# A change to a kernel

A Trainium2 kernel in Tile for eight cores. Each change is traced through the code before it is run; then its result is given, and at the end why.

## The inputs

From the reference program:

~~~python
D_MODEL = 1024
BATCH = 1
SEQ = 2048
DEPTH = 1
SSM_WIDTH = D_MODEL // 2
SSM_GROUP = 16
SSM_GROUPS = SSM_WIDTH // SSM_GROUP
SSM_STATE = 64
SB_HEAD_DIM = 64
SB_WIDTH = D_MODEL // 2
SB_HEADS = SB_WIDTH // SB_HEAD_DIM
MIX_WIDTH = SSM_WIDTH + SB_WIDTH
IN_WIDTH = SSM_WIDTH + 3 * SB_WIDTH
Q_BLOCK = 128
MEM_LEN = 256
XA_HEADS = 4
XA_HEAD_DIM = 128
XA_WIDTH = XA_HEADS * XA_HEAD_DIM
D_FF = 4 * D_MODEL
NORM_EPS = 1e-6
DT_MIN = 1e-3
DT_MAX = 1e-1
kernel_name = "hymba_s5_stickbreaking_block"
~~~

The reference program's inputs, by name, type and shape, before any split over the cores:

~~~text
x: bfloat16 [1, 2048, 1024]
mem: bfloat16 [1, 256, 1024]
g_mix: bfloat16 [1, 1024]
w_in: bfloat16 [1, 1024, 2048]
ssm_a_re: bfloat16 [1, 32, 64]
ssm_a_im: bfloat16 [1, 32, 64]
ssm_log_dt: bfloat16 [1, 32]
ssm_b_re: bfloat16 [1, 32, 64, 16]
ssm_b_im: bfloat16 [1, 32, 64, 16]
ssm_c_re: bfloat16 [1, 32, 16, 64]
ssm_c_im: bfloat16 [1, 32, 16, 64]
ssm_d: bfloat16 [1, 512]
ssm_w_glu: bfloat16 [1, 512, 512]
sb_g_q: bfloat16 [1, 64]
sb_g_k: bfloat16 [1, 64]
g_out_ssm: bfloat16 [1, 512]
g_out_sb: bfloat16 [1, 512]
w_out: bfloat16 [1, 1024, 1024]
g_xa: bfloat16 [1, 1024]
g_mem: bfloat16 [1, 1024]
xa_w_q: bfloat16 [1, 1024, 512]
xa_w_kv: bfloat16 [1, 1024, 1024]
xa_g_q: bfloat16 [1, 128]
xa_g_k: bfloat16 [1, 128]
xa_w_o: bfloat16 [1, 512, 1024]
g_mlp: bfloat16 [1, 1024]
w_up: bfloat16 [1, 1024, 4096]
w_down: bfloat16 [1, 4096, 1024]
~~~

## The kernel

This version passes the check below. Parts that the changes do not touch are left out, as marked.

~~~python
import numpy as np
import ml_dtypes
import concourse.bass as bass
from concourse import mybir
F32 = mybir.dt.float32
F16 = mybir.dt.float16
I32 = mybir.dt.int32
BF16 = mybir.dt.bfloat16
AF = mybir.ActivationFunctionType
OP = mybir.AluOpType
AX = mybir.AxisListType
P = 128
R = 8
GROUPS = [list(range(8))]
EPS = 1e-6
BSCALE = 32.0
MAGIC = 12582912.0
NRING = 19
TWO_PI = 6.283185307179586
def input_shard_spec():
    eight = ("core_a", "core_b", "hbm")
    return {
# ... lines 23 to 32 left out
def bc(ap, n):
    return ap.unsqueeze(2).broadcast_to([ap.shape[0], ap.shape[1], n])
def kernel(tc, ins, outs):
    nc = tc.nc
    out = outs[0]
    V, A, G, T, S = nc.vector, nc.scalar, nc.gpsimd, nc.tensor, nc.sync
# ... lines 39 to 41 left out
    with es:
        sb = es.enter_context(tc.tile_pool(name="sb", bufs=1))
        wk = es.enter_context(tc.tile_pool(name="wk", bufs=2))
        ps = es.enter_context(tc.tile_pool(name="ps", bufs=2, space=bass.MemoryType.PSUM))
        es.enter_context(tc.manual_schedule())
        def big(name):
            return ps.tile([P, 2, 512], F32, name=name, tag="big", bufs=2)
        def ring(name):
            return sb.tile([P, 4096], BF16, name=name, tag="ring", bufs=NRING)
        def k2(name, shape=(P, 1024), dt=F16):
            return wk.tile(list(shape), dt, name=name, tag="k2", bufs=3)
        def k1(name, shape=(P, 512), dt=F16):
            return wk.tile(list(shape), dt, name=name, tag="k1", bufs=2)
        def bank(name, tag="s", dt=F32):
            return ps.tile([P, 512 if dt == F32 else 1024], dt, name=name, tag=tag, bufs=2)
# ... lines 57 to 62 left out
        NP_ = 17
        NPH = NP_ + 256
# ... lines 65 to 67 left out
        kidx_d = nc.inline_tensor(np.concatenate([np.tile(ks, (P, 1)), sgn], axis=1).astype(np.float32), "kidx")
        x_sb = [sb.tile([P, 1024], BF16, name=f"x{t}") for t in range(2)]
        for t in range(2):
            S.dma_start(x_sb[t][:], ins["x"][0, bass.ds(pid * P + 1024 * t, P), :])
        kc = sb.tile([P, 4 * P], BF16, name="kc")
        small = sb.tile([P, 2048], BF16, name="small", tag="y2")
        npos = [0]
        def tiny(rows, dt=BF16):
            npos[0] += P
            v = small[0:rows, npos[0] - P:npos[0]]
            return v if dt == BF16 else v.bitcast(dt)
        s5 = sb.tile([P, 2048], F32, name="s5", tag="x2t")
        pos = [0]
        def carve(shape, dt=F32):
            n = int(np.prod(shape))
            w = n if dt == F32 else (n + 1) // 2
            v = s5[:, pos[0]:pos[0] + w]
            pos[0] += w
            if dt != F32:
                v = v.bitcast(dt)[:, 0:n]
            if len(shape) == 2:
                v = v.rearrange("p (a b) -> p a b", a=shape[0])
            elif len(shape) == 3:
                v = v.rearrange("p (a b c) -> p a b c", a=shape[0], b=shape[1])
            return v
        gm, gst, gqs = tiny(8), tiny(26), tiny(2)
# ... lines 94 to 114 left out
        ident = kc[:, 0:P].bitcast(F16)
        triA, triB, negm = (kc[:, i * P:(i + 1) * P] for i in range(1, 4))
        gh = [[ring(f"gh{t}{q}")[:].bitcast(F16).rearrange("p (r k i) -> p r k i", r=8, k=4) for q in range(2)]
              for t in range(2)]
# ... lines 119 to 121 left out
        wrt = ring("wrt")
        wr = wrt[:, 0:2048].rearrange("p (k n) -> p k n", k=8)
        memT = [wrt[:, 2048 + 1024 * t:3072 + 1024 * t].bitcast(F16).rearrange("p (k i) -> p k i", k=8) for t in range(2)]
        S.dma_start(wmine, ins["w_in"][0].rearrange("p (j s c) -> p j s c", j=4, s=8))
        S.dma_start(gst[24:25, :], ins["xa_g_q"][:, :])
        S.dma_start(gst[25:26, :], ins["xa_g_k"][:, :])
        for n, nm in enumerate(("g_xa", "g_mem", "g_mlp")):
            S.dma_start(gst[8 * n:8 * n + 8, :], ins[nm][0, :].rearrange("(k p) -> k p", p=P))
        memt = sb.tile([P, 2, 1024], BF16, name="memt", tag="yT")
        S.dma_start(memt[:], ins["mem"][0].rearrange("(t p) d -> p t d", p=P))
        wkv_d = ins["xa_w_kv"][0].rearrange("(k p) (c n) -> c p k n", p=P, c=2)
        wkv = []
        for c in range(2):
            wkv.append(ring(f"wkv{c}")[:].rearrange("p (k n) -> p k n", k=8))
        S.dma_start(wkv[0], wkv_d[0])
        sxr = ring("sxr")
        tab = ring("tab")[:].bitcast(F32).rearrange("p (a g c) -> p a g c", a=2, g=4)
        misc = ring("misc")
# ... lines 140 to 142 left out
        mg = sb.tile([P, 4096], BF16, name="mg", tag="mg")
# ... lines 144 to 147 left out
        def wo_src(c, hf):
            return ins["w_out"][0, 512 * hf:512 * hf + 512, c * 512:(c + 1) * 512].rearrange("(r p) n -> p r n", p=64)
        for c in range(2):
            wo.append(ring(f"wo{c}")[:].rearrange("p (r n) -> p r n", r=8))
        wq = ring("wq")[:].rearrange("p (k n) -> p k n", k=8)
        wxo = ring("wxo")[:].rearrange("p (h n) -> p h n", h=4)
        wup_d = ins["w_up"][0].rearrange("(k p) (b n) -> b p k n", p=P, n=512)
        wdn_d = ins["w_down"][0].rearrange("(b f p) n -> b p f n", p=P, f=4)
        tin = sb.tile([P, 16], F32, name="tin")
        rr = tin[:, 0:4].rearrange("p (t h) -> p t h", t=2)
        ones = tin[:, 4:5].bitcast(F16)
        scrap = tin[0:1, 6:8].bitcast(F16)
        rx, rx2, ep2, cm = (tin[:, i:i + 2] for i in (8, 10, 12, 14))
        mhalf = sb.tile([P, 4], F32, name="mhalf")
        G.memset(mhalf[:], -0.5)
        def rpow(dst, src, scale, n, pool=True, scr=None, eps=EPS):
            if pool:
                V.tensor_scalar(dst, src, scale, eps, OP.mult, OP.add)
                G.tensor_tensor(dst, dst, mhalf[:, 0:n], OP.pow)
                return
            if scr is None:
                scr = [wk.tile([P, 4], F32, name=nm, tag=nm, bufs=1) for nm in ("nms", "nt")]
            ms, t_ = (v[:, 0:n] for v in scr)
            V.tensor_scalar(ms, src, scale, eps, OP.mult, OP.add)
            V.tensor_scalar(dst.bitcast(I32), ms.bitcast(I32), -0.5, 1597463007.0, OP.mult, OP.add)
            for _ in range(3):
                V.scalar_tensor_tensor(t_, dst, -0.5, dst, OP.mult, OP.mult)
                V.tensor_tensor(t_, t_, ms, OP.mult)
                V.scalar_tensor_tensor(dst, t_, 1.5, dst, OP.add, OP.mult)
        def sumsq(xt, h, ss, on_act):
            if on_act:
                A.activation(h, xt, AF.Square, accum_out=ss)
            else:
                V.tensor_tensor_reduce(h, xt, xt, 1.0, 0.0, OP.mult, OP.add, ss)
        def trans(h, name, gains, dst, tag):
            pt = ps.tile([P, 1024], F16, name="pt_" + name, tag=tag, bufs=2)
            for q in range(2):
                for k in range(4 * q, 4 * q + 4):
                    T.transpose(pt[:, k * P:(k + 1) * P], h[:, k * P:(k + 1) * P], ident)
                V.tensor_tensor(dst[:, 4 * q:4 * q + 4], pt[:, 512 * q:512 * q + 512].rearrange("p (k t) -> p k t", k=4),
                                bc(gains[:, 4 * q:4 * q + 4], P), OP.mult)
        def norm_T(xt, name, gains, dst, rs, tag="s"):
            h = k2("h")
            ss = wk.tile([P, 1], F32, name="ss", tag="ss", bufs=2)
            sumsq(xt, h[:], ss[:], True)
            rpow(rs, ss[:], 1.0 / 1024, 1)
            V.tensor_scalar(h[:], xt, rs, None, OP.mult)
            yield
            trans(h, name, gains, dst, tag)
            yield
        def scaled_T(t, name, gains, dst):
            h, junk = k2("h"), k2("junk")
            V.tensor_scalar(h[:], x2[t], rx[:, t:t + 1], None, OP.mult)
            ss = wk.tile([P, 1], F32, name="ss", tag="ss", bufs=2)
            A.activation(junk[:], x2[t], AF.Square, accum_out=ss[:])
            trans(h, name, gains, dst, "big")
            V.tensor_scalar(ss[:], ss[:], 1.0 / 1024, EPS, OP.mult, OP.add)
            return ss
        def run(*gens):
            gens = list(gens)
            while gens:
                for g_ in list(gens):
                    try:
                        next(g_)
                    except StopIteration:
                        gens.remove(g_)
        def take(g_, n):
            for _ in range(n):
                try:
                    next(g_)
                except StopIteration:
                    return
        def run2(main, n, other):
            for _ in other:
                take(main, n)
            for _ in main:
                pass
        def par(*gens):
            gens = list(gens)
            while gens:
                for g_ in list(gens):
                    try:
                        next(g_)
                    except StopIteration:
                        gens.remove(g_)
                yield
        def chain(*gens):
            for g_ in gens:
                yield from g_
        gm16, gq16, af = tiny(8, F16), tiny(2, F16), k1("af", (8, P), F32)[:]
        i32 = carve([8])[0:8]
        V.tensor_copy(gm16, gm)
        ptg0 = bank("ptg0", dt=F16, tag="o")
        T.transpose(ptg0[:, 0:8], gm16, ident[0:8, 0:8])
        gmT = sb.tile([P, 8], F32, name="gmT")
        V.tensor_copy(gmT[:], ptg0[:, 0:8])
        V.tensor_copy(i32, ident[0:8, 0:8])
        V.tensor_copy(gq16, gqs)
        V.tensor_copy(af, ast)
        hT = [sb.tile([P, 8, P], F16, name=f"hT{t}", tag=f"hT{t}") for t in range(2)]
        nt = [norm_T(x_sb[t][:], f"a{t}", gmT[:], hT[t][:], rx[:, t:t + 1]) for t in range(2)]
        for t in range(2):
            take(nt[t], 1)
        G.tensor_copy(wpk[:, :, 0:2, :], wmine[:, 1:3].rearrange("p j s c -> p s j c"))
        A.copy(wpk[:, :, 2, :], wmine[:, 0])
        A.copy(wpk[:, :, 3, :], wmine[:, 3])
        def exchange(dst, src):
            with tc.collective(replica_groups=GROUPS, shared_outs=[dst], sems=1) as cc:
                (recv,) = cc.sems
                inc = cc.remote_dma_broadcast_einops(dst, src, remote_sem=recv, rearrange="R p S f -> S p R f")
                cc.wait_inc(recv, inc, acquire=[dst])
        pieces = [gh[t][q].rearrange("p r k i -> p r (k i)") for t in range(2) for q in range(2)]
        with tc.collective(replica_groups=GROUPS, shared_outs=[wr] + pieces, sems=5) as cc:
            inc = cc.remote_dma_broadcast_einops(wr, wpk.rearrange("p s a c -> p s (a c)"), remote_sem=cc.sems[4],
                                                 rearrange="R p S f -> S p R f")
            cc.wait_inc(cc.sems[4], inc, acquire=[wr])
            for t in range(2):
                take(nt[t], 1)
                for q in range(2):
                    i = 2 * t + q
# ... lines 268 to 272 left out
        V.tensor_scalar(ep2, rx2, EPS, None, OP.mult)
        pta = bank("pta", tag="o")
        T.transpose(pta[:, 0:8], af, i32)
        ptq0 = bank("ptq0", dt=F16, tag="o")
        T.transpose(ptq0[:, 0:2], gq16, ident[0:2, 0:2])
        gqk = sb.tile([P, 2], F32, name="gqk")
        lam, dt_, ld, rd = carve([2, 4]), carve([4]), carve([2, 4]), carve([4])
        mag = carve([4, NP_])
        ssc = carve([2, 4 * NP_]).rearrange("p a (g k) -> p a g k", g=4)
        ap_ = carve([2, 4 * NP_]).rearrange("p a (g k) -> p a g k", g=4)
        sxf = sxr[:].bitcast(F32)
        BAz = sxr[:, 0:2048].bitcast(F16).rearrange("p (g s n) -> p g s n", g=4, s=8)
        u1, u2 = (sxf[:, 1024 + 512 * i:1536 + 512 * i].rearrange("p (g s c) -> p g s c", g=4, s=8) for i in range(2))
        bb, bA = carve([2, 4, 16]), carve([2, 4, 16])
        t4 = carve([4, 16])
        sm = carve([6, 4])
        phf = ring_sp0.bitcast(F32)
        pf, pr_ = (phf[:, 1024 * i:1024 * i + 1024].rearrange("p (g c) -> p g c", g=4) for i in range(2))
        sinr, cosr = tab[:, 0], tab[:, 1]
        def pw(a, i, lo, n):
            return ap_[:, i, :, lo:lo + n].unsqueeze(3).broadcast_to([P, 4, n, 16])
        def rep(v, n):
            return v.unsqueeze(2).broadcast_to([P, 4, n, 16])
        def kb_(lo, n):
            return kidx[:, lo:lo + n].unsqueeze(1).broadcast_to([P, 4, n])
        def frac(E, f_, r_, lo, n):
            E.tensor_tensor(f_, kb_(lo, n), bc(ld[:, 1], n), OP.mult)
            E.tensor_scalar(r_, f_, MAGIC, MAGIC, OP.add, OP.subtract)
            E.tensor_tensor(f_, f_, r_, OP.subtract)
        def cosine(tc_):
            G.tensor_tensor(tc_, tc_, tc_, OP.mult)
            G.tensor_scalar(tc_, tc_, -2.0, 1.0, OP.mult, OP.add)
        G.memset(BAz, 0.0)
        c16t = carve([2, P], F16)[0:64]
        cf = spr[3].bitcast(F32)
        v1, v2 = (cf[:, 512 * i:512 * i + 512].rearrange("p (g s c) -> p g s c", g=4, s=8) for i in range(2))
        cA = cf[:, 1024:1152].rearrange("p (i g c) -> p i g c", i=2, g=4)
        t4c = cf[:, 1152:1216].rearrange("p (g c) -> p g c", g=4)
        CA = cf[:, 1280:1536].bitcast(F16).rearrange("p (g s c) -> p g s c", g=4, s=8)
        Bz = cf[:, 1536:1792].bitcast(F16).rearrange("p (g n) -> p g n", g=4)
        CAz = misc[:, 0:2048].bitcast(F16).rearrange("p (g s n) -> p g s n", g=4, s=8)
        G.memset(CAz, 0.0)
        G.memset(Bz, 0.0)
        def prep():
            V.tensor_copy(lam, pta[:, 0:8].rearrange("p (a g) -> p a g", a=2))
            A.activation(dt_, ldt, AF.Exp)
            G.tensor_tensor(ld, lam, dt_.unsqueeze(1).broadcast_to([P, 2, 4]), OP.mult)
            G.tensor_scalar(ld[:, 1], ld[:, 1], 1.0 / TWO_PI, None, OP.mult)
            G.tensor_tensor(mag, kb_(0, NP_), bc(ld[:, 0], NP_), OP.mult)
            G.tensor_scalar(rd, ld[:, 1], MAGIC, MAGIC, OP.add, OP.subtract)
            A.activation(mag, mag, AF.Exp)
            G.tensor_tensor(ld[:, 1], ld[:, 1], rd, OP.subtract)
            sfr = k1("sfr", (P, 2, 4, NP_), F32)
            frac(G, sfr[:, 0], sfr[:, 1], 0, NP_)
            A.activation(ssc[:, 0], sfr[:, 0], AF.Sin, scale=TWO_PI * (1 - 1e-7))
            A.activation(ssc[:, 1], sfr[:, 0], AF.Sin, scale=TWO_PI / 2)
            cosine(ssc[:, 1])
            G.tensor_copy(c16t[:, 0, 0:64], cst[:, 0:64])
            G.tensor_scalar(c16t[:, 0, 64:128], cst[:, 64:128], -1.0, None, OP.mult)
            G.tensor_scalar(c16t[:, 1, 0:64], cst[:, 64:128], -1.0, None, OP.mult)
            G.tensor_scalar(c16t[:, 1, 64:128], cst[:, 0:64], -1.0, None, OP.mult)
            G.tensor_copy(b_sb[64:128], b_sb[0:64])
            V.tensor_copy(gqk[:], ptq0[:, 0:2])
            G.tensor_tensor(gqk[:, 0:1], gqk[:, 0:1], gqk[:, 1:2], OP.mult)
            G.tensor_scalar(gqk[:, 0:1], gqk[:, 0:1], 64 ** -0.5, None, OP.mult)
            yield
            frac(V, pf, pr_, NP_, 256)
            A.activation(sinr, pf, AF.Sin, scale=kidx[:, NPH:NPH + 1])
            A.activation(cosr, pf, AF.Sin, scale=TWO_PI / 2)
            cosine(cosr)
            G.tensor_tensor(ap_[:, 0], mag, ssc[:, 1], OP.mult)
            G.tensor_tensor(ap_[:, 1], mag, ssc[:, 0], OP.mult)
# ... lines 345 to 373 left out
            for g in range(4):
                V.tensor_tensor(BAz[:, g, :, 16 * g:16 * g + 16], u1[:, g], u2[:, g], OP.add)
            for g in range(4):
                V.tensor_copy(Bz[:, g].rearrange("p (h n) -> p h n", h=2)[:, :, 16 * g:16 * g + 16],
                              BAz[:, g, 7, 16 * g:16 * g + 16].unsqueeze(1).broadcast_to([P, 2, 16]))
            yield
        prp = prep()
        r1 = sb.tile([P, R, 2, 2, P], F16, name="r1", tag="r1")
        blk = tiny(P)
        G.memset(blk, 0.0)
        for h in range(2):
            G.memset(blk[64 * h:64 * h + 64, 64 * h:64 * h + 64], 1.0 / 64)
        def project(t):
            pjs, sqs = [], []
            v4 = lambda v: v.rearrange("p (r i) -> p r i", r=4)
            for c in range(2):
                r0 = 4 * c
                pj = big(f"pj{t}{c}")
                for a in range(2):
                    for k in range(8):
                        T.matmul(pj[:, a], lhsT=wr[:, k, P * a:P * a + P], rhs=gh[t][k // 4][:, r0:r0 + 4, k % 4, :],
                                 start=(k == 0), stop=(k == 7))
                sq = k1("sq", dt=BF16)
                A.activation(sq[:], pj[:, 0], AF.Square)
                A.copy(r1[64:128, r0:r0 + 4, t, 0, :].rearrange("p r (s c) -> p r c s", s=8),
                       pj[0:64, 1].rearrange("p (r c s) -> p r c s", r=4, s=8))
                A.copy(r1[64:128, r0:r0 + 4, t, 1, :], pj[64:128, 1].rearrange("p (r i) -> p r i", r=4))
                pjs.append(pj)
                sqs.append(sq)
                yield
            pm = bank(f"pm{t}")
            for b in range(8):
                T.matmul(pm[:, 2 * b:2 * b + 2], lhsT=sqs[b // 4][:, P * (b % 4):P * (b % 4) + P], rhs=blk[:, 0:P:64],
                         start=True, stop=True)
            rs = wk.tile([P, 16], F32, name="rs8", tag="s8", bufs=2)
            rh = wk.tile([P, 16], F16, name="rh8", tag="s8h", bufs=1)
            rpow(rs[:], pm[:, 0:16], 1.0, 16, False, scr16)
            V.tensor_copy(rh[:], rs[:])
            yield
            for c in range(2):
                r0 = 4 * c
                pb = bank(f"pb{t}{c}", tag="so"[c])
                for b in range(4):
                    o_ = 8 * c + 2 * b
                    for h in range(2):
                        T.matmul(pb[64 * h:64 * h + 64, P * b:P * b + P], lhsT=rh[:, o_ + h:o_ + h + 1].broadcast_to([P, 64]),
                                 rhs=ident, start=True, stop=True)
                rb = k2("rb", (P, 512), F32)
                A.copy(rb[:], pb[:])
                pj = pjs[c]
                V.tensor_tensor(r1[0:64, r0:r0 + 4, t, 0, :], v4(pj[0:64, 0]), v4(rb[0:64, :]), OP.mult)
                V.scalar_tensor_tensor(r1[0:64, r0:r0 + 4, t, 1, :], v4(pj[64:128, 0]), gqk[64:128, 0:1], v4(rb[64:128, :]),
                                       OP.mult, OP.mult)
            yield
        def c_side():
            ptc = bank("ptc", dt=F16, tag="o")
            for i in range(2):
                T.transpose(ptc[:, i * 64:(i + 1) * 64], c16t[:, i], ident[0:64, 0:64])
            V.tensor_scalar(cA, ptc[:, 0:128].rearrange("p (i g c) -> p i g c", i=2, g=4),
                            1.0 / BSCALE, None, OP.mult)
            G.tensor_tensor(v1, rep(cA[:, 0], 8), pw(ap_, 0, 1, 8), OP.mult)
            G.tensor_tensor(v2, rep(cA[:, 1], 8), pw(ap_, 1, 1, 8), OP.mult)
            for g in range(4):
                G.tensor_tensor(CAz[:, g, :, 16 * g:16 * g + 16], v1[:, g], v2[:, g], OP.add)
            G.tensor_tensor(CA[:, :, 0, :], cA[:, 0], bc(ap_[:, 0, :, 0], 16), OP.mult)
            G.tensor_tensor(t4c, cA[:, 1], bc(ap_[:, 1, :, 0], 16), OP.mult)
            G.tensor_tensor(CA[:, :, 0, :], CA[:, :, 0, :], t4c, OP.add)
            G.tensor_tensor(CA[:, :, 1:8, :], v1[:, :, 0:7], v2[:, :, 0:7], OP.add)
        take(prp, 1)
        mrs = wk.tile([P, 2], F32, name="mrs", tag="rs", bufs=2)
        mh = [k2(f"mh{t}") for t in range(2)]
        for t in range(2):
            ss = wk.tile([P, 1], F32, name="ss", tag="ss", bufs=2)
            sumsq(memt[:, t], mh[t][:], ss[:], True)
            rpow(mrs[:, t:t + 1], ss[:], 1.0 / 1024, 1, False)
            V.tensor_scalar(mh[t][:], memt[:, t], mrs[:, t:t + 1], None, OP.mult)
        g16 = tiny(26, F16)
        V.tensor_copy(g16, gst)
        ptg = bank("ptg", dt=F16, tag="o")
        T.transpose(ptg[:, 0:26], g16, ident[0:26, 0:26])
        gT = sb.tile([P, 26], F32, name="gT")
        V.tensor_copy(gT[:], ptg[:, 0:26])
        V.tensor_tensor(gqk[:, 1:2], gT[:, 24:25], gT[:, 25:26], OP.mult)
        V.tensor_scalar(gqk[:, 1:2], gqk[:, 1:2], 128 ** -0.5, None, OP.mult)
        for t in range(2):
            trans(mh[t], f"m{t}", gT[:, 8:16], memT[t], "s")
        kxT = sb.tile([P, 4, 256], F16, name="kxT")
        vx = sb.tile([P, 2, 512], F16, name="vx")
        def mem_k():
            kns = []
            for t in range(2):
                pk = bank(f"pk{t}", tag="o")
                for k in range(8):
                    T.matmul(pk[:], lhsT=memT[t][:, k], rhs=wkv[0][:, k], start=(k == 0), stop=(k == 7))
                src = pk[:].rearrange("p (h d) -> p h d", h=4)
                sq = k2("sqk", (P, 4, P), F32)
                A.activation(sq[:], src, AF.Square)
                s8 = wk.tile([P, 4], F32, name="s4", tag="s4", bufs=2)
                V.tensor_reduce(s8[:], sq[:], AX.X, OP.add)
                rpow(s8[:], s8[:], 1.0 / 128, 4, False)
                kn = k1("kn", (P, 4, P))
                V.tensor_tensor(kn[:], src, bc(s8[:], P), OP.mult)
                kns.append(kn)
                yield
            pt = bank("ptk", dt=F16, tag="o")
            for t in range(2):
                for h in range(4):
                    T.transpose(pt[:, (4 * t + h) * P:(4 * t + h + 1) * P], kns[t][:, h], ident)
            V.tensor_scalar(kxT[:].rearrange("p h (t m) -> p t h m", t=2), pt[:].rearrange("p (t h m) -> p t h m", t=2, h=4),
                            gqk[:, 1:2], None, OP.mult)
            yield
        def mem_v():
            for t in range(2):
                pv = bank(f"pv{t}", tag="o")
                for k in range(8):
                    T.matmul(pv[:], lhsT=memT[t][:, k], rhs=wkv[1][:, k], start=(k == 0), stop=(k == 7))
                A.copy(vx[:, t], pv[:])
                yield
        def gate(ap):
            S.dma_start(scrap, ap)
        gate(gh[1][1][0:1, 0, 0, 0:4])
        S.dma_start(wkv[1], wkv_d[1])
        S.dma_start(gso[:, 0:64], ins["g_out_ssm"][0, :].rearrange("(k p) -> k p", p=64))
        S.dma_start(gso[:, 64:128], ins["g_out_sb"][0, :].rearrange("(k p) -> k p", p=64))
        for c in range(2):
            for hf in range(2):
                S.dma_start(wo[c][64 * hf:64 * hf + 64], wo_src(c, hf))
        S.dma_start(wglu, ins["ssm_w_glu"][0].rearrange("(r p) n -> p r n", p=64))
        S.dma_start(wq, ins["xa_w_q"][0].rearrange("(k p) n -> p k n", p=P))
        S.dma_start(wxo, ins["xa_w_o"][0].rearrange("(k p) n -> p k n", p=P))
        take(prp, 1)
        run(mem_k())
        take(prp, 1)
        pjs = [project(t) for t in range(2)]
        take(pjs[0], 2)
        run(prp)
        run(pjs[0])
        late_ = {}
        def late_prep():
            c_side()
            go16 = tiny(8, F16)
            V.tensor_copy(go16, gso)
            ptg3 = bank("ptg3", dt=F16, tag="o")
            T.transpose(ptg3[:, 0:8], go16, ident[0:8, 0:8])
            V.tensor_scalar(goT[0:64], ptg3[0:64, 0:8], 0.5, None, OP.mult)
            V.tensor_copy(goT[64:128], ptg3[64:128, 0:8])
            d16 = tiny(1, F16)
            V.tensor_copy(d16, dsk)
            ptd = bank("ptd", dt=F16, tag="o")
            T.transpose(ptd[:, 0:1], d16, ident[0:1, 0:1])
            V.tensor_copy(dT, ptd[:, 0:1])
            yield
            Min = late_["Min"] = sb.tile([P, 4, 4, P], F16, name="Min", tag="y2")
            for hb in range(2):
                ptm = bank("ptm", dt=F16)
                for i in range(8):
                    g, m = 2 * hb + i // 4, i % 4
                    T.transpose(ptm[:, i * P:(i + 1) * P], BAz[:, g, 2 * m:2 * m + 2].rearrange("p s n -> p (s n)"), ident)
                V.tensor_copy(Min[:, 2 * hb:2 * hb + 2], ptm[:].rearrange("p (g m n) -> p g m n", g=2, m=4))
            yield
        goT = sb.tile([P, 8], F32, name="goT")
        dT = carve([1])
        Kt = carve([8, 64], F16)
        def lag_kernels():
            pK = ps.tile([P, 8, 64], F32, name="pK", tag="o", bufs=2)
            for g in range(4):
                T.matmul(pK[:, :, 16 * g:16 * g + 16], lhsT=Bz[:, g], rhs=CA[:, g], start=True, stop=True)
            V.memset(Kt[64:128, 0], 0.0)
            V.tensor_copy(Kt[0:64, 1:8], pK[0:64, 1:8])
            V.tensor_copy(Kt[64:128, 2:8], pK[64:128, 1:7])
            for h in range(2):
                V.scalar_tensor_tensor(Kt[64 * h:64 * h + 64, h], ident[64 * h:64 * h + 64, 64 * h:64 * h + 64],
                                       dT[64 * h:64 * h + 64], pK[64 * h:64 * h + 64, 0], OP.mult, OP.add)
        wup, wdn = [], []
        def load_mlp(n_up, n_dn):
            while len(wup) < n_up:
                b = len(wup)
                wup.append(ring(f"wup{b}")[:].rearrange("p (k n) -> p k n", k=8))
                S.dma_start(wup[b], wup_d[b])
            while len(wdn) < n_dn:
                b = len(wdn)
                wdn.append(ring(f"wdn{b}")[:].rearrange("p (f n) -> p f n", f=4))
                S.dma_start(wdn[b], wdn_d[b])
        vT = r1[64:128, :, :, 1, :]
        def kblk(b):
            return r1[0:64, b % 8, b // 8, 1, :]
        def qblk(c, lo):
            r0 = (4 * c) % 8
            return r1[0:64, r0 + lo:r0 + 4, c // 2, 0, :]
        def spu(c, kb, n=1):
            u = (0, 4, 12, 24)[c] + kb
            u %= 32
            if n == 1:
                return spb[u // 8][:, u % 8]
            return spb[u // 8][:, u % 8:u % 8 + n]
        def soft(c):
            for i in (3, 2, 1, 0):
                kb = 4 * c + i
                pz = big("pz")
                w = 512 - P * i
                T.matmul(pz[:, 0, P * i:512], lhsT=kblk(kb), rhs=qblk(c, i), start=True, stop=True)
                T.matmul(pz[:, 0, P * i:P * i + P], lhsT=ident, rhs=negm, start=False, stop=True,
                         skip_group_check=True)
                A.activation(spu(c, kb)[:, P * i:512], pz[:, 0, P * i:512], AF.Softplus)
                yield
            for kb in range(4 * c - 1, -1, -2):
                pz = big("pz")
                for e in range(2):
                    T.matmul(pz[:, e], lhsT=kblk(kb - 1 + e), rhs=qblk(c, 0), start=True, stop=True)
                A.activation(spu(c, kb - 1, 2), pz[:], AF.Softplus)
                yield
        dvn = misc[:, 3072:4096].bitcast(F16).rearrange("p (b d) -> p b d", b=16)
        def attend(pair):
            st = {c: (bank(f"pS{c}"), bank(f"po{c}", tag="o")) for c in pair}
            late = {}
            def finish(c):
                if c not in late:
                    return
                kb, lo, pr, first = late.pop(c)
                pS, po = st[c]
                if kb > 0:
                    T.matmul(pS[:, lo:512], lhsT=triB, rhs=spu(c, kb)[:, lo:512],
                             start=False, stop=True, skip_group_check=True)
                T.matmul(po[64:128, lo:512], lhsT=dvn[:, kb], rhs=pr[:, lo:512],
                         start=first, stop=True, skip_group_check=True)
            for step in range(4 * pair[1] + 4):
                for c in pair:
                    sl = step - 4 * (pair[1] - c)
                    kb = 4 * c + 3 - sl
                    if sl < 0:
                        continue
                    finish(c)
                    pS, po = st[c]
                    lo = max(0, kb - 4 * c) * P
                    T.matmul(pS[:, lo:512], lhsT=triA, rhs=spu(c, kb)[:, lo:512],
                             start=(sl == 0), stop=True, skip_group_check=True)
                    pr = wk.tile([P, 512], F16, name="pr", tag="pr", bufs=2)
                    A.activation(pr[:, lo:512], pS[:, lo:512], AF.Exp, scale=-1.0)
                    if kb >= 4 * c:
                        V.tensor_tensor(pr[:, lo:lo + P], pr[:, lo:lo + P], triB, OP.mult)
                    late[c] = (kb, lo, pr, sl == 0)
                    yield
            for c in pair:
                finish(c)
            for c in pair:
                t, r0 = c // 2, (4 * c) % 8
                pov = st[c][1][64:128, :].rearrange("p (r i) -> p r i", r=4)
                dst = yT[64:128, r0:r0 + 4, t, :]
                V.tensor_tensor(dst[:, :, 1:P], pov[:, :, 1:P], vT[:, r0:r0 + 4, t, 0:P - 1], OP.add)
                if r0:
                    V.tensor_tensor(dst[:, :, 0], pov[:, :, 0], vT[:, r0 - 1:r0 + 3, t, P - 1], OP.add)
                else:
# ... lines 626 to 628 left out
                    else:
                        V.tensor_tensor(dst[:, 0:1, 0], pov[:, 0:1, 0], vT[:, 7:8, 0, P - 1], OP.add)
                yield
        X = sxf.rearrange("p (a g c) -> p a g c", a=2, g=4)
        Xr, X2 = X[:, 0], X[:, 1]
        U2 = sb.tile([P, 4, 256], F16, name="U2", tag="hT0")
        dvT = mg[:, 0:2048].bitcast(F16)
        dv = dvT[64:128, :].rearrange("p (t r i) -> p t r i", t=2, r=8)
        def per_tile(t):
            for h in range(2):
                V.tensor_copy(U2[64 * h:64 * h + 64].rearrange("p m (t r c) -> p t m r c", t=2, r=8)[:, t],
                              r1[64:128, :, t, 0, :].rearrange("p r (m h c) -> p h m r c", m=4, h=2)[:, h])
            V.tensor_tensor(dv[:, t, :, 1:P], vT[:, :, t, 0:P - 1], vT[:, :, t, 1:P], OP.subtract)
            V.tensor_tensor(dv[:, t, 1:8, 0], vT[:, 0:7, t, P - 1], vT[:, 1:8, t, 0], OP.subtract)
            if t == 0:
                V.tensor_scalar(dv[:, 0, 0:1, 0], vT[:, 0:1, 0, 0], -1.0, None, OP.mult)
            else:
                V.tensor_tensor(dv[:, 1, 0:1, 0], vT[:, 7:8, 0, P - 1], vT[:, 0:1, 1, 0], OP.subtract)
            ptv = bank(f"ptv{t}", dt=F16, tag="o")
            for b in range(8):
                T.transpose(ptv[:, b * 64:(b + 1) * 64], dvT[64:128, (8 * t + b) * P:(8 * t + b + 1) * P],
                            ident[64:128, 64:128])
            V.tensor_copy(dvn[:, 8 * t:8 * t + 8], ptv[:, 0:512].rearrange("p (b d) -> p b d", b=8))
        Sp = misc[:, 2048:3072].bitcast(F16).rearrange("p (g c) -> p g c", g=4)
        def s5_states():
            V.memset(Sp[:, :, 0:1], 0.0)
            for h in range(2):
                px = bank(f"px{h}")
                pxv = px[:].rearrange("p (b c) -> p b c", b=2)
                gs = slice(2 * h, 2 * h + 2)
# ... lines 659 to 664 left out
                V.tensor_tensor(X2[64:128, gs], pxv[0:64], sinr[0:64, gs], OP.mult)
                V.tensor_tensor(Xr[:, gs], Xr[:, gs], X2[:, gs], OP.add)
                for g in range(2 * h, 2 * h + 2):
                    V.tensor_tensor_scan(Xr[:, g], mag[:, g, 8:9].broadcast_to([P, 256]), Xr[:, g], 0.0, OP.mult, OP.add)
                V.tensor_tensor(X2[0:64, gs], Xr[64:128, gs], sinr[64:128, gs], OP.mult)
                V.tensor_tensor(X2[64:128, gs], Xr[0:64, gs], sinr[0:64, gs], OP.mult)
                V.tensor_tensor(Xr[:, gs], Xr[:, gs], cosr[:, gs], OP.mult)
                V.tensor_tensor(Sp[:, gs, 1:256], Xr[:, gs, 0:255], X2[:, gs, 0:255], OP.subtract)
        s0, s1, s2 = soft(0), soft(1), soft(2)
        run(s0)
        take(s1, 2)
        take(pjs[1], 2)
        run(pjs[1])
        take(s1, 2)
        lp = late_prep()
        take(lp, 1)
        per_tile(0)
        run(s1)
        take(lp, 1)
        per_tile(1)
        load_mlp(6, 0)
        sgen = chain(s2)
        take(sgen, 2)
        for _ in s5_states():
            take(sgen, 1)
        run(mem_v())
        run(sgen)
        yT = sb.tile([P, R, 2, P], F16, name="yT", tag="yT")
        pys = {}
        def s5_out():
            for q in range(2):
                py = big(f"py{q}")
                pys[q] = pyv = py[:].rearrange("p a (b c) -> p (a b) c", b=2)
                for s4 in range(4):
                    sp_ = q * 4 + s4
                    for m in range(sp_ // 2 + 1):
                        T.matmul(pyv[0:64, s4], lhsT=Kt[:, sp_ - 2 * m], rhs=U2[:, m], start=(m == 0), stop=False)
                    for g in range(4):
                        T.matmul(pyv[0:64, s4], lhsT=CAz[:, g, sp_], rhs=Sp[:, g], start=False, stop=(g == 3))
                    yield
        lag_kernels()
        at = attend((0, 1))
        take(at, 4)
        for _ in s5_out():
            take(at, 1)
        run(at)
        for q in range(2):
            for s4 in range(4):
# ... lines 713 to 715 left out
        y2 = sb.tile([P, R, 2, P], F16, name="y2", tag="y2")
# ... lines 717 to 719 left out
        x2t = sb.tile([P, 2, 1024], F32, name="x2t", tag="x2t")
# ... lines 721 to 742 left out
        def glu(t):
# ... lines 744 to 751 left out
            pt = ps.tile([P, 1024], F16, name="ptgl", tag="big", bufs=2)
# ... lines 753 to 757 left out
        def xattn(t, pool):
            h2T = sb.tile([P, 8, P], F16, name=f"h2T{t}", tag=f"hT{t}")
# ... lines 760 to 768 left out
            s8 = wk.tile([P, 4], F32, name="s4q", tag="s4", bufs=2)
# ... lines 770 to 775 left out
            pt = ps.tile([P, 1024], F16, name="ptq", tag="big", bufs=2)
# ... lines 777 to 785 left out
            mx = wk.tile([P, 4], F32, name="mx", tag="mx", bufs=2)
            V.tensor_reduce(mx[:], scv, AX.X, OP.max, negate=True)
            pe = k2("pe", (P, 4, 256))
            sm4 = wk.tile([P, 4], F32, name="sm4", tag="sm4", bufs=2)
# ... lines 790 to 797 left out
            pt = ps.tile([P, 1024], F16, name="ptp", tag="big", bufs=2)
# ... lines 799 to 821 left out
        def mlp_norm(t):
            h3T = sb.tile([P, 8, P], F16, name=f"h3T{t}", tag=f"hT{t}")
            act[t] = (sb.tile([P, 32, P], BF16, name=f"act{t}", tag=("r1", "mg")[t]), h3T)
            ss = scaled_T(t, f"f{t}", gT[:, 16:24], h3T)
            V.tensor_scalar(ss[:], ss[:], rx2[:, t:t + 1], None, OP.mult)
            V.reciprocal(cm[:, t:t + 1], ss[:])
            yield
        def mlp_up(t, act_ok):
            a, h3T = act[t]
            for fq in range(8):
                pu = ps.tile([P, 4, P], F32, name="pu", tag="o", bufs=2)
# ... lines 833 to 844 left out
        def mlp_down(t):
            a, _ = act[t]
            for c in range(2):
# ... lines 848 to 853 left out
                of = wk.tile([P, 512], BF16, name="of", tag="pr", bufs=2)
# ... lines 855 to 866 left out
        for _ in s3:
# ... lines 868 to 879 left out
        at = attend((2, 3))
        for _ in c0:
# ... lines 882 to 888 left out
        for _ in mixer_half(1, 1, y2[64:128, :, 1], x2[1], "big"):
            take(m0, 1)
        load_mlp(8, 8)
        for _ in chain(xattn(1, False), mlp_norm(1)):
# ... lines 893 to 897 left out
~~~

## The check

Each version is built for the chip and then run in the instruction-level simulator with its race detector on. The run must end, and the outputs must be finite and agree with the reference within bounds. A version can fail by a data race, a semaphore race, a deadlock, NaN or inf, wrong values, a read of memory that it has not written, or a refusal by the build. The simulator fills memory that was never written with NaN and refuses most reads of bytes that still belong to an earlier tile. Tile gives a tile its slot at its first write; tiles of one tag take their slots in the order in which the code first writes them, while other ready work may be reordered; a deadlock over slots is found when the kernel is built.

## Change 1, to the kernel above

~~~diff
--- before.py
+++ after.py
@@ -160,6 +160,9 @@
         rx, rx2, ep2, cm = (tin[:, i:i + 2] for i in (8, 10, 12, 14))
         mhalf = sb.tile([P, 4], F32, name="mhalf")
         G.memset(mhalf[:], -0.5)
+        sxf = sxr[:].bitcast(F32)
+        BAz = sxr[:, 0:2048].bitcast(F16).rearrange("p (g s n) -> p g s n", g=4, s=8)
+        G.memset(BAz, 0.0)
         def rpow(dst, src, scale, n, pool=True, scr=None, eps=EPS):
             if pool:
                 V.tensor_scalar(dst, src, scale, eps, OP.mult, OP.add)
@@ -170,7 +173,7 @@
             ms, t_ = (v[:, 0:n] for v in scr)
             V.tensor_scalar(ms, src, scale, eps, OP.mult, OP.add)
             V.tensor_scalar(dst.bitcast(I32), ms.bitcast(I32), -0.5, 1597463007.0, OP.mult, OP.add)
-            for _ in range(3):
+            for _ in range(2):
                 V.scalar_tensor_tensor(t_, dst, -0.5, dst, OP.mult, OP.mult)
                 V.tensor_tensor(t_, t_, ms, OP.mult)
                 V.scalar_tensor_tensor(dst, t_, 1.5, dst, OP.add, OP.mult)
@@ -280,8 +283,6 @@
         mag = carve([4, NP_])
         ssc = carve([2, 4 * NP_]).rearrange("p a (g k) -> p a g k", g=4)
         ap_ = carve([2, 4 * NP_]).rearrange("p a (g k) -> p a g k", g=4)
-        sxf = sxr[:].bitcast(F32)
-        BAz = sxr[:, 0:2048].bitcast(F16).rearrange("p (g s n) -> p g s n", g=4, s=8)
         u1, u2 = (sxf[:, 1024 + 512 * i:1536 + 512 * i].rearrange("p (g s c) -> p g s c", g=4, s=8) for i in range(2))
         bb, bA = carve([2, 4, 16]), carve([2, 4, 16])
         t4 = carve([4, 16])
@@ -302,7 +303,6 @@
         def cosine(tc_):
             G.tensor_tensor(tc_, tc_, tc_, OP.mult)
             G.tensor_scalar(tc_, tc_, -2.0, 1.0, OP.mult, OP.add)
-        G.memset(BAz, 0.0)
         c16t = carve([2, P], F16)[0:64]
         cf = spr[3].bitcast(F32)
         v1, v2 = (cf[:, 512 * i:512 * i + 512].rearrange("p (g s c) -> p g s c", g=4, s=8) for i in range(2))
@@ -311,11 +311,11 @@
         CA = cf[:, 1280:1536].bitcast(F16).rearrange("p (g s c) -> p g s c", g=4, s=8)
         Bz = cf[:, 1536:1792].bitcast(F16).rearrange("p (g n) -> p g n", g=4)
         CAz = misc[:, 0:2048].bitcast(F16).rearrange("p (g s n) -> p g s n", g=4, s=8)
-        G.memset(CAz, 0.0)
-        G.memset(Bz, 0.0)
         def prep():
             V.tensor_copy(lam, pta[:, 0:8].rearrange("p (a g) -> p a g", a=2))
             A.activation(dt_, ldt, AF.Exp)
+            V.tensor_copy(gqk[:], ptq0[:, 0:2])
+            yield
             G.tensor_tensor(ld, lam, dt_.unsqueeze(1).broadcast_to([P, 2, 4]), OP.mult)
             G.tensor_scalar(ld[:, 1], ld[:, 1], 1.0 / TWO_PI, None, OP.mult)
             G.tensor_tensor(mag, kb_(0, NP_), bc(ld[:, 0], NP_), OP.mult)
@@ -332,7 +332,6 @@
             G.tensor_scalar(c16t[:, 1, 0:64], cst[:, 64:128], -1.0, None, OP.mult)
             G.tensor_scalar(c16t[:, 1, 64:128], cst[:, 0:64], -1.0, None, OP.mult)
             G.tensor_copy(b_sb[64:128], b_sb[0:64])
-            V.tensor_copy(gqk[:], ptq0[:, 0:2])
             G.tensor_tensor(gqk[:, 0:1], gqk[:, 0:1], gqk[:, 1:2], OP.mult)
             G.tensor_scalar(gqk[:, 0:1], gqk[:, 0:1], 64 ** -0.5, None, OP.mult)
             yield
@@ -384,35 +383,37 @@
         for h in range(2):
             G.memset(blk[64 * h:64 * h + 64, 64 * h:64 * h + 64], 1.0 / 64)
         def project(t):
-            pjs, sqs = [], []
             v4 = lambda v: v.rearrange("p (r i) -> p r i", r=4)
-            for c in range(2):
-                r0 = 4 * c
-                pj = big(f"pj{t}{c}")
-                for a in range(2):
-                    for k in range(8):
-                        T.matmul(pj[:, a], lhsT=wr[:, k, P * a:P * a + P], rhs=gh[t][k // 4][:, r0:r0 + 4, k % 4, :],
-                                 start=(k == 0), stop=(k == 7))
-                sq = k1("sq", dt=BF16)
-                A.activation(sq[:], pj[:, 0], AF.Square)
-                A.copy(r1[64:128, r0:r0 + 4, t, 0, :].rearrange("p r (s c) -> p r c s", s=8),
-                       pj[0:64, 1].rearrange("p (r c s) -> p r c s", r=4, s=8))
-                A.copy(r1[64:128, r0:r0 + 4, t, 1, :], pj[64:128, 1].rearrange("p (r i) -> p r i", r=4))
-                pjs.append(pj)
-                sqs.append(sq)
-                yield
+            def mm(dst, a, c):
+                for k in range(8):
+                    T.matmul(dst[:, c], lhsT=wr[:, k, P * a:P * a + P], rhs=gh[t][k // 4][:, 4 * c:4 * c + 4, k % 4, :],
+                             start=(k == 0), stop=(k == 7))
+            qk = big(f"qk{t}")
+            mm(qk, 0, 0)
+            mm(qk, 0, 1)
+            sq = k2("sq", (P, 2, 512), BF16)
+            A.activation(sq[:], qk[:], AF.Square)
+            yield
+            uv = big(f"uv{t}")
+            mm(uv, 1, 0)
             pm = bank(f"pm{t}")
             for b in range(8):
-                T.matmul(pm[:, 2 * b:2 * b + 2], lhsT=sqs[b // 4][:, P * (b % 4):P * (b % 4) + P], rhs=blk[:, 0:P:64],
+                T.matmul(pm[:, 2 * b:2 * b + 2], lhsT=sq[:, b // 4, P * (b % 4):P * (b % 4) + P], rhs=blk[:, 0:P:64],
                          start=True, stop=True)
             rs = wk.tile([P, 16], F32, name="rs8", tag="s8", bufs=2)
             rh = wk.tile([P, 16], F16, name="rh8", tag="s8h", bufs=1)
             rpow(rs[:], pm[:, 0:16], 1.0, 16, False, scr16)
             V.tensor_copy(rh[:], rs[:])
-            yield
+            mm(uv, 1, 1)
             for c in range(2):
                 r0 = 4 * c
-                pb = bank(f"pb{t}{c}", tag="so"[c])
+                A.copy(r1[64:128, r0:r0 + 4, t, 0, :].rearrange("p r (s c) -> p r c s", s=8),
+                       uv[0:64, c].rearrange("p (r c s) -> p r c s", r=4, s=8))
+                A.copy(r1[64:128, r0:r0 + 4, t, 1, :], v4(uv[64:128, c]))
+            yield
+            for c in range(2):
+                r0 = 4 * c
+                pb = bank(f"pb{t}{c}")
                 for b in range(4):
                     o_ = 8 * c + 2 * b
                     for h in range(2):
@@ -420,9 +421,8 @@
                                  rhs=ident, start=True, stop=True)
                 rb = k2("rb", (P, 512), F32)
                 A.copy(rb[:], pb[:])
-                pj = pjs[c]
-                V.tensor_tensor(r1[0:64, r0:r0 + 4, t, 0, :], v4(pj[0:64, 0]), v4(rb[0:64, :]), OP.mult)
-                V.scalar_tensor_tensor(r1[0:64, r0:r0 + 4, t, 1, :], v4(pj[64:128, 0]), gqk[64:128, 0:1], v4(rb[64:128, :]),
+                V.tensor_tensor(r1[0:64, r0:r0 + 4, t, 0, :], v4(qk[0:64, c]), v4(rb[0:64, :]), OP.mult)
+                V.scalar_tensor_tensor(r1[0:64, r0:r0 + 4, t, 1, :], v4(qk[64:128, c]), gqk[64:128, 0:1], v4(rb[64:128, :]),
                                        OP.mult, OP.mult)
             yield
         def c_side():
@@ -440,6 +440,12 @@
             G.tensor_tensor(CA[:, :, 0, :], CA[:, :, 0, :], t4c, OP.add)
             G.tensor_tensor(CA[:, :, 1:8, :], v1[:, :, 0:7], v2[:, :, 0:7], OP.add)
         take(prp, 1)
+        g16 = tiny(26, F16)
+        V.tensor_copy(g16, gst)
+        ptg = bank("ptg", dt=F16)
+        T.transpose(ptg[:, 0:26], g16, ident[0:26, 0:26])
+        gT = sb.tile([P, 26], F32, name="gT")
+        V.tensor_copy(gT[:], ptg[:, 0:26])
         mrs = wk.tile([P, 2], F32, name="mrs", tag="rs", bufs=2)
         mh = [k2(f"mh{t}") for t in range(2)]
         for t in range(2):
@@ -447,16 +453,13 @@
             sumsq(memt[:, t], mh[t][:], ss[:], True)
             rpow(mrs[:, t:t + 1], ss[:], 1.0 / 1024, 1, False)
             V.tensor_scalar(mh[t][:], memt[:, t], mrs[:, t:t + 1], None, OP.mult)
-        g16 = tiny(26, F16)
-        V.tensor_copy(g16, gst)
-        ptg = bank("ptg", dt=F16, tag="o")
-        T.transpose(ptg[:, 0:26], g16, ident[0:26, 0:26])
-        gT = sb.tile([P, 26], F32, name="gT")
-        V.tensor_copy(gT[:], ptg[:, 0:26])
+        for t in range(2):
+            trans(mh[t], f"m{t}", gT[:, 8:16], memT[t], "s")
+        take(prp, 1)
         V.tensor_tensor(gqk[:, 1:2], gT[:, 24:25], gT[:, 25:26], OP.mult)
         V.tensor_scalar(gqk[:, 1:2], gqk[:, 1:2], 128 ** -0.5, None, OP.mult)
-        for t in range(2):
-            trans(mh[t], f"m{t}", gT[:, 8:16], memT[t], "s")
+        G.memset(CAz, 0.0)
+        G.memset(Bz, 0.0)
         kxT = sb.tile([P, 4, 256], F16, name="kxT")
         vx = sb.tile([P, 2, 512], F16, name="vx")
         def mem_k():
@@ -502,12 +505,14 @@
         S.dma_start(wq, ins["xa_w_q"][0].rearrange("(k p) n -> p k n", p=P))
         S.dma_start(wxo, ins["xa_w_o"][0].rearrange("(k p) n -> p k n", p=P))
         take(prp, 1)
-        run(mem_k())
+        mk = mem_k()
+        take(mk, 2)
+        pjs = [project(t) for t in range(2)]
+        take(pjs[0], 1)
+        run(mk)
+        take(pjs[0], 2)
         take(prp, 1)
-        pjs = [project(t) for t in range(2)]
-        take(pjs[0], 2)
-        run(prp)
-        run(pjs[0])
+        take(pjs[1], 1)
         late_ = {}
         def late_prep():
             c_side()
@@ -569,12 +574,11 @@
         def soft(c):
             for i in (3, 2, 1, 0):
                 kb = 4 * c + i
-                pz = big("pz")
-                w = 512 - P * i
-                T.matmul(pz[:, 0, P * i:512], lhsT=kblk(kb), rhs=qblk(c, i), start=True, stop=True)
-                T.matmul(pz[:, 0, P * i:P * i + P], lhsT=ident, rhs=negm, start=False, stop=True,
+                pz = bank("pzd", tag="o")[:] if c < 2 else big("pz")[:, 0]
+                T.matmul(pz[:, P * i:512], lhsT=kblk(kb), rhs=qblk(c, i), start=True, stop=True)
+                T.matmul(pz[:, P * i:P * i + P], lhsT=ident, rhs=negm, start=False, stop=True,
                          skip_group_check=True)
-                A.activation(spu(c, kb)[:, P * i:512], pz[:, 0, P * i:512], AF.Softplus)
+                A.activation(spu(c, kb)[:, P * i:512], pz[:, P * i:512], AF.Softplus)
                 yield
             for kb in range(4 * c - 1, -1, -2):
                 pz = big("pz")
@@ -671,10 +675,12 @@
                 V.tensor_tensor(Xr[:, gs], Xr[:, gs], cosr[:, gs], OP.mult)
                 V.tensor_tensor(Sp[:, gs, 1:256], Xr[:, gs, 0:255], X2[:, gs, 0:255], OP.subtract)
         s0, s1, s2 = soft(0), soft(1), soft(2)
-        run(s0)
+        take(s0, 2)
+        take(pjs[1], 1)
+        take(s0, 2)
         take(s1, 2)
-        take(pjs[1], 2)
         run(pjs[1])
+        run(prp)
         take(s1, 2)
         lp = late_prep()
         take(lp, 1)
~~~

### Trace

1. Hunks in order.
 - `sxf`, `BAz` and `G.memset(BAz, 0.0)` move up beside `mhalf` (ring tile `sxr`).
 - `rpow` runs two Newton rounds instead of three.
 - The memsets of `CAz` (`misc`) and `Bz` (`spr[3]`) move behind the memory transposes.
 - `prep` gains an early `yield`; the `gqk` copy moves in front of it.
 - `project` is regrouped: `qk` and `uv` on tag "big" (two banks each), `sq` on k2, `pm` and both `pb` on "s".
 - `g16`/`ptg`/`gT` move up; `ptg` goes from "o" to "s".
 - The drivers of `mk`, `pjs`, `prp`, `s0` and `s1` are interleaved anew.
 - `soft` puts diagonal tiles of c=0,1 on "o".

2. Is `sxr` defined and free at the new memset? `sxr = ring("sxr")` stands earlier. `BAz` covers bf16 columns 0:2048; `u1`,`u2` start at float 1024, which is bf16 column 2048, so they do not overlap. The diagonal writes `BAz[:, g, :, 16 * g:16 * g + 16]` still come later. The memset changes the order of first writes in the ring tag, but `sxr` is a long-lived tile that was first written before the weights loaded behind `gate` anyway. The left-out ring allocations (119 to 121, 140 to 142) prevent an exact count of 19 slots.

3. Two Newton rounds: the integer seed is off by about 3.4 %. One round squares it, times 1.5: about 1.75e-3. The second gives about 4.6e-6. The Trainium skill's VectorE page says integers pass through fp32, which costs at most about 64 units of the seed's 2^23 mantissa, negligible against 3.4 %. The results feed F16 (`rh`, `kn`, `mh`), whose step is near 5e-4. Accuracy holds.

4. `prep` by hand. Trip 1: `lam`, `dt_`, and `V.tensor_copy(gqk[:], ptq0[:, 0:2])`. Trip 2, after the memory `trans`: `ld`, `mag`, `ssc`, `c16t`, and the product `gqk[:, 0:1]` with `gqk[:, 1:2]`. Does the overwrite `V.tensor_tensor(gqk[:, 1:2], gT[...])` reach that product's input too soon? It stands after the second `take(prp, 1)`, so the Pool read precedes it in the code and the dependency orders it. Trip 3, before `mk`: `sinr`, `cosr`, `ap_`. Trip 4 follows `take(pjs[0], 2)`; `run(prp)` ends it. The added `take` matches the added `yield`.

5. Memsets of `CAz` and `Bz`. `Bz` is filled in the last printed part of `prep`, `CAz` in `c_side`. Both follow the memsets, which stand before trip 3. What newly precedes them is trips 1 and 2, which write `ld`, `mag`, `sfr`, `ssc`, `c16t`, `b_sb`. None of these lives in those bytes: they are carved from `s5`, or in a k1 tile (`sfr`), not in `misc` or `spr[3]`. The zero blocks remain zero.

6. "big", two slots. `qk0` takes slot 0, `uv0` slot 1. `qk1` needs one of the two slots free: `uv0`'s last readers are its `A.copy` reads, `qk0`'s are the V products in the third part of `project(0)`. `take(pjs[0], 1)` then `take(pjs[0], 2)` reaches the third `yield`, so those readers are written before `take(pjs[1], 1)`. `uv1` needs the other slot, whose last readers are also written. Does a diagonal tile intrude between? c=0 and c=1 use "o"; the first `big("pz")` is in `run(s1)`, after `run(pjs[1])`. No cycle arises.

7. "s", two slots: `ptg`, `pt_m0`, `pt_m1`, `pm0`, `pb00`, `pb01`, `pm1`, `pb10`, `pb11`, `ptm`. Each is read (`gT`, `trans`, `rpow`, `A.copy(rb[:], pb[:])`) before the second next one is written.
 "o": `ptg0`, `pta`, `ptq0`, `pk0`, `pk1`, `ptk`, then the `pzd` tiles. `pta` and `ptq0` are drained in trip 1, ahead of `pk0`; each `pzd` is drained by its Softplus. Total PSUM stays 4+2+2 banks.

8. "k2", three slots of 2048 bytes. `sq` of `(P, 2, 512)` BF16 is 2048 bytes, as large as the others. Order: `mh0`, `mh1`, `sqk0`, `sqk1`, `sq0`, `rb`, `rb`, `sq1`, `rb`, `rb`. `sq0` lives to the `pm0` matmuls, which come before `rb`. `sq1` lives to `pm1`, likewise. "k1" holds `af`, `sfr`, `kn0`, `kn1`; both predecessors are drained before the `kn` tiles. `rh8` with one slot: `rh1` follows the `pb0x` matmuls.

9. Operands in `project`. `mm(qk, 0, 0)` writes bank 0 with k=0 start, k=7 stop; `mm(qk, 0, 1)` bank 1. Column c of `qk` covers ranks 4c to 4c+3, the same ranks `pj` held. `sq[:, b // 4, ...]` picks the matching half. `uv[0:64, c]` and `uv[64:128, c]` replace `pj[..., 1]`. Does interleaving `pm` between `mm(uv, 1, 0)` and `mm(uv, 1, 1)` break a group? The skill's PSUM page ties a `first_mm` clear to one bank × quadrant; `pm` and the two `uv` halves are three banks, and each uv group has closed. The V product has one PSUM input (`qk`) and `rb` in SBUF, legal by that page.

10. `soft` on "o": the tile is viewed `[:]`, two-dimensional; the other branch `big("pz")[:, 0]` is too. For i=3 columns 384:512 are written, masked with start=False on the just-written columns, then Softplus reads 384:512. For i=0 the whole row is written; the mask adds to 0:128. No unwritten column is read. s0 and s1 diagonals read `kblk` 0 to 7 and `qblk` with t=0 only, all written by `project(0)`. `project(1)` writes t=1 ranges.

11. Does `run(prp)` after `s0` collide with spread buffers? `phf` is `ring_sp0`, and `spb` may alias it (definition left out). Printed uses of `pf` end in trip 3, before `s0`. `cf` is `spr[3]`; if `spb` follows `spr`, units 24 to 31 start with c=3, later. Lines 345 to 373 are left out, so a later scratch use of `pf` cannot be excluded, but the printed tail reads `u1`,`u2`,`BAz` only. `run(prp)` still precedes `late_prep` (`ap_`, `BAz`) and `lag_kernels` (`Bz`).

12. `gT` is ready before `trans(mh[t], ..., gT[:, 8:16], ...)`; `g16` keeps its `tiny` place after `blk`, so no `tiny` position shifts. `kxT` reads `gqk[:, 1:2]` in `run(mk)`, after its write.

13. Weighing: no fault is established. The riskiest new access is the `gqk[:, 1:2]` overwrite beside the Pool product, closed by the second `take(prp, 1)` standing before it; the `ring_sp0` alias is a residual doubt resting on left-out lines. The forecast is a pass.

Verdict before the run: it passes the check (chance of passing: 82 in 100).

### Result

The version passed the check.

## Why change 1 passed

A near version deadlocked:

~~~text
concourse.bass_interp.DeadlockException: Deadlock detected!
Tile pz_572 (needed by I-573, InstMatmult from kernel.py::577) is waiting for a slot of tag 'big' of pool 'ps' (bufs=2); all of that tag's slots are held by pj10_512, pj11_551.
If the tiles on a line above must be live at the same time, raise bufs= for their tag or give some of them another tag.
Core 0, ins I-574, InstMatmult from kernel.py::578 deadlocked waiting for instruction I-573, InstMatmult from kernel.py::577 to start in instruction I-574
Core 0, ins I-575, InstActivation from kernel.py::580 deadlocked waiting for instruction I-574, InstMatmult from kernel.py::578 to complete in instruction I-575
[cut]
~~~

From that version to this one (the hunks that bear on the fault; 4 others are left out):

~~~diff
--- before.py
+++ after.py
@@ -383,24 +384,20 @@
             G.memset(blk[64 * h:64 * h + 64, 64 * h:64 * h + 64], 1.0 / 64)
         def project(t):
-            pjs, sqs = [], []
             v4 = lambda v: v.rearrange("p (r i) -> p r i", r=4)
-            for c in range(2):
-                r0 = 4 * c
-                pj = big(f"pj{t}{c}")
-                for a in range(2):
-                    for k in range(8):
-                        T.matmul(pj[:, a], lhsT=wr[:, k, P * a:P * a + P], rhs=gh[t][k // 4][:, r0:r0 + 4, k % 4, :],
-                                 start=(k == 0), stop=(k == 7))
-                sq = k1("sq", dt=BF16)
-                A.activation(sq[:], pj[:, 0], AF.Square)
-                A.copy(r1[64:128, r0:r0 + 4, t, 0, :].rearrange("p r (s c) -> p r c s", s=8),
-                       pj[0:64, 1].rearrange("p (r c s) -> p r c s", r=4, s=8))
-                A.copy(r1[64:128, r0:r0 + 4, t, 1, :], pj[64:128, 1].rearrange("p (r i) -> p r i", r=4))
-                pjs.append(pj)
-                sqs.append(sq)
-                yield
+            def mm(dst, a, c):
+                for k in range(8):
+                    T.matmul(dst[:, c], lhsT=wr[:, k, P * a:P * a + P], rhs=gh[t][k // 4][:, 4 * c:4 * c + 4, k % 4, :],
+                             start=(k == 0), stop=(k == 7))
+            qk = big(f"qk{t}")
+            mm(qk, 0, 0)
+            mm(qk, 0, 1)
+            sq = k2("sq", (P, 2, 512), BF16)
+            A.activation(sq[:], qk[:], AF.Square)
+            yield
+            uv = big(f"uv{t}")
+            mm(uv, 1, 0)
             pm = bank(f"pm{t}")
             for b in range(8):
-                T.matmul(pm[:, 2 * b:2 * b + 2], lhsT=sqs[b // 4][:, P * (b % 4):P * (b % 4) + P], rhs=blk[:, 0:P:64],
+                T.matmul(pm[:, 2 * b:2 * b + 2], lhsT=sq[:, b // 4, P * (b % 4):P * (b % 4) + P], rhs=blk[:, 0:P:64],
                          start=True, stop=True)
             rs = wk.tile([P, 16], F32, name="rs8", tag="s8", bufs=2)
@@ -408,8 +405,14 @@
             rpow(rs[:], pm[:, 0:16], 1.0, 16, False, scr16)
             V.tensor_copy(rh[:], rs[:])
-            yield
+            mm(uv, 1, 1)
             for c in range(2):
                 r0 = 4 * c
-                pb = bank(f"pb{t}{c}", tag="so"[c])
+                A.copy(r1[64:128, r0:r0 + 4, t, 0, :].rearrange("p r (s c) -> p r c s", s=8),
+                       uv[0:64, c].rearrange("p (r c s) -> p r c s", r=4, s=8))
+                A.copy(r1[64:128, r0:r0 + 4, t, 1, :], v4(uv[64:128, c]))
+            yield
+            for c in range(2):
+                r0 = 4 * c
+                pb = bank(f"pb{t}{c}")
                 for b in range(4):
                     o_ = 8 * c + 2 * b
@@ -419,7 +422,6 @@
                 rb = k2("rb", (P, 512), F32)
                 A.copy(rb[:], pb[:])
-                pj = pjs[c]
-                V.tensor_tensor(r1[0:64, r0:r0 + 4, t, 0, :], v4(pj[0:64, 0]), v4(rb[0:64, :]), OP.mult)
-                V.scalar_tensor_tensor(r1[0:64, r0:r0 + 4, t, 1, :], v4(pj[64:128, 0]), gqk[64:128, 0:1], v4(rb[64:128, :]),
+                V.tensor_tensor(r1[0:64, r0:r0 + 4, t, 0, :], v4(qk[0:64, c]), v4(rb[0:64, :]), OP.mult)
+                V.scalar_tensor_tensor(r1[0:64, r0:r0 + 4, t, 1, :], v4(qk[64:128, c]), gqk[64:128, 0:1], v4(rb[64:128, :]),
                                        OP.mult, OP.mult)
             yield
@@ -502,13 +505,12 @@
         S.dma_start(wq, ins["xa_w_q"][0].rearrange("(k p) n -> p k n", p=P))
         S.dma_start(wxo, ins["xa_w_o"][0].rearrange("(k p) n -> p k n", p=P))
+        take(prp, 1)
         mk = mem_k()
         take(mk, 2)
+        pjs = [project(t) for t in range(2)]
+        take(pjs[0], 1)
+        run(mk)
+        take(pjs[0], 2)
         take(prp, 1)
-        pjs = [project(t) for t in range(2)]
-        take(pjs[0], 2)
-        run(mk)
-        take(pjs[0], 1)
-        take(prp, 1)
-        run(pjs[0])
         take(pjs[1], 1)
         late_ = {}
@@ -573,10 +575,9 @@
             for i in (3, 2, 1, 0):
                 kb = 4 * c + i
-                pz = big("pz")
-                w = 512 - P * i
-                T.matmul(pz[:, 0, P * i:512], lhsT=kblk(kb), rhs=qblk(c, i), start=True, stop=True)
-                T.matmul(pz[:, 0, P * i:P * i + P], lhsT=ident, rhs=negm, start=False, stop=True,
+                pz = bank("pzd", tag="o")[:] if c < 2 else big("pz")[:, 0]
+                T.matmul(pz[:, P * i:512], lhsT=kblk(kb), rhs=qblk(c, i), start=True, stop=True)
+                T.matmul(pz[:, P * i:P * i + P], lhsT=ident, rhs=negm, start=False, stop=True,
                          skip_group_check=True)
-                A.activation(spu(c, kb)[:, P * i:512], pz[:, 0, P * i:512], AF.Softplus)
+                A.activation(spu(c, kb)[:, P * i:512], pz[:, P * i:512], AF.Softplus)
                 yield
             for kb in range(4 * c - 1, -1, -2):
@@ -675,10 +676,10 @@
                 V.tensor_tensor(Sp[:, gs, 1:256], Xr[:, gs, 0:255], X2[:, gs, 0:255], OP.subtract)
         s0, s1, s2 = soft(0), soft(1), soft(2)
-        run(s0)
+        take(s0, 2)
         take(pjs[1], 1)
+        take(s0, 2)
         take(s1, 2)
-        take(pjs[1], 1)
+        run(pjs[1])
         run(prp)
-        run(pjs[1])
         take(s1, 2)
         lp = late_prep()
~~~

The near version broke at tag `big`, which has two slots. The rule, from the code and the message: a tile keeps its slot until its last reader, and when all of the tag's slots are held by such tiles, their last readers must not wait on work queued behind a new tile of the tag.

In the near version `project` keeps `pj{t}{c}` until the products after `rb`. `take(pjs[1], 1)` takes pj10, `run(s0)` uses the other slot, and a second `take(pjs[1], 1)` takes pj11. Then `take(s1, 2)` asks for a third tile: pz_572, needed by I-573. The products that free pj10 and pj11 need `pb` matmuls that come later, in `run(pjs[1])`, on the same TensorE queue behind I-573. The message names exactly those two holders.

Two things prevent it now. `bank("pzd", tag="o")[:] if c < 2` keeps every diagonal tile of s0 and s1 off `big`; their first `big("pz")` is in the `run(s1)` that follows `run(pjs[1])`. And `uv1` is read by `A.copy` in its own part, so only `qk1` stays held. Whether either alone suffices is not run. The original kernel issued no `pz` between `take(pjs[1], 2)` and `run(pjs[1])`.

On a chip. No chip run of this version is shown, and a pass in the simulator leaves that open.

The trace in hindsight. The forecast was right. Step 6 decided it: it counted `qk` and `uv` on the two slots of "big", asked whether a diagonal tile intrudes, and closed that with the first `big("pz")` in `run(s1)` after `run(pjs[1])`. The near run confirms that this is the place that breaks. Step 13 ranked the `gqk[:, 1:2]` overwrite as riskiest; its closing line stands. Step 2 left the ring slot count open, and step 11 guessed at an alias of `ring_sp0` over left-out lines; the pass settles both for the simulator.

To carry over. When generators that hold PSUM tiles across yields are interleaved anew, list per tag which tiles are still unread at each resume, and check that, where they hold all of the tag's slots, no new tile of that tag is queued on TensorE ahead of the matmuls their last readers need.
